# A change to a kernel

A Trainium2 kernel in Tile. Each change is traced through the code before it is run; then its result is given, and at the end why.

## The inputs

From the reference program:

~~~python
D_MODEL = 1024
BATCH = 1
SEQ = 256
DEPTH = 2
HEAD_DIM = 64
BLOCK = 128
ROPE_THETA = 10000.0
EPS = 1e-6
A_HEADS = 8
IDX_HEADS = 4
IDX_DIM = 64
TOPK_MAX = 256
B_Q_HEADS = 8
B_KV_HEADS = 2
WINDOW = 128
C_HEADS = 8
A_WIDTH = A_HEADS * HEAD_DIM
B_WIDTH = B_Q_HEADS * HEAD_DIM
B_KV_WIDTH = B_KV_HEADS * HEAD_DIM
C_WIDTH = C_HEADS * HEAD_DIM
SPLIT_SIZES = (
    A_WIDTH, A_WIDTH, A_WIDTH, A_WIDTH,
    IDX_HEADS * IDX_DIM, IDX_DIM, IDX_HEADS,
    B_WIDTH, B_KV_WIDTH, B_KV_WIDTH, B_WIDTH,
    C_WIDTH, C_WIDTH, C_WIDTH, C_WIDTH,
    D_MODEL, D_MODEL, D_MODEL,
)
D_IN = int(sum(SPLIT_SIZES))
SPLIT_OFFSETS = [int(o) for o in np.cumsum(SPLIT_SIZES)[:-1]]
CTX_LEN = 256
GRID_W = 64
N_MIXERS = 4
GROUP_W = D_MODEL // N_MIXERS
D_MIX = GROUP_W * N_MIXERS
HG_DK = 64
HG_DV = 64
HG_HEADS = GROUP_W // HG_DV
HG_CHUNK = 64
GA_HEADS = GROUP_W // HEAD_DIM
GA_KV = GA_HEADS // 2
DF_V = 64
DF_QK = DF_V // 2
DF_HEADS = GROUP_W // DF_V
WN_KV = WN_HEADS // 2
def setup_inputs(seed=0):
    out = dict(first_inputs(seed))
    for name, value in second_inputs(seed + 1).items():
        if name != "x":
            out[name + "_2"] = value
    return out
def setup_inputs(seed=0):
    import zlib
    import numpy as np
    out = dict(_drawn_inputs(seed))
    spreads = {}
    factors = {'norm_g': 8.0,
     'b_ada': 7.13,
     'sinks': 8.0,
     'w_br_a': 3.265,
     'w_br_b': 3.764,
     'final_g': 2.832,
     'ctx_2': 4.631,
     'b_ada_2': 8.0,
     'hg_lb_logits_2': 8.0,
     'hg_norm_g_2': 45.002,
     'ga_q_norm_g_2': 8.0,
     'ga_k_norm_g_2': 22.012,
     'df_lambda_2': 8.0,
     'df_subln_g_2': 64.0,
     'wn_sink_2': 64.0}
    for name, (base, spread) in spreads.items():
        noise = np.random.default_rng([zlib.crc32(name.encode()), seed]).standard_normal(out[name].shape)
        drawn = base * np.exp(spread * noise) if base else spread * noise
        out[name] = __import__('jax').numpy.asarray(drawn.astype(out[name].dtype))
    for name, factor in factors.items():
        out[name] = (out[name] * factor).astype(out[name].dtype)
    return out
~~~

## The kernel

This version passes the check below. Parts that the changes do not touch are left out, as marked.

~~~python
import math
from collections import deque
from contextlib import ExitStack
import concourse.bass as bass
import concourse.tile as tile
from concourse import mybir
F32 = mybir.dt.float32
F32R = mybir.dt.float32r
BF = mybir.dt.bfloat16
U8 = mybir.dt.uint8
AF = mybir.ActivationFunctionType
OP = mybir.AluOpType
AX = mybir.AxisListType
NEG = -1.0e30
FILL = -3.0e38
TAKEN = -3.3e38
TAKEN_TH = -3.2e38
EPS = 1e-6
LN_EPS = 1e-5
ALPHA = 4.0 ** 0.25
OFF1 = dict(aq=0, ak=512, av=1024, ag=1536, idx=2048, bq=2372, bkv=2884, bg=3140,
            cq=3652, ck=4164, cv=4676, cg=5188, ma=5700, mb=6724, mc=7748)
def _ap(t, base, dims):
    return bass.AP(tensor=t.tensor, offset=base.offset,
                   ap=[[base.ap[0][0], base.ap[0][1]]] + [list(d) for d in dims])
def _flat(t):
    n = len(t.shape)
    ax = "abcd"[:n - 1]
    return t.rearrange("p " + " ".join(ax) + " -> p (" + " ".join(ax) + ")")
_CF = (("cfill", (128,)), ("ctri", (128,)), ("cs64", (2, 2, 64)),
       ("cs32", (2, 2, 32)), ("dmask", (4,)))
_COLS = 188
_CB = (("identb", (128,), BF), ("bandm", (3, 128), BF), ("gmask", (5, 32), U8), ("gmask32", (128,), U8),
       ("gmask64", (128,), U8))
class Halves:
    def __init__(self, ts):
        self.ts = ts
    def __getitem__(self, i):
        _, k = i[:2]
        if isinstance(k, int):
            return self.ts[k // 4][(i[0], k % 4) + tuple(i[2:])]
        h = k.start // 4
        return self.ts[h][(i[0], slice(k.start - 4 * h, k.stop - 4 * h)) + tuple(i[2:])]
    def parts(self):
        return [(t, slice(4 * h, 4 * h + 4)) for h, t in enumerate(self.ts)]
def _parts(t):
    return t.parts() if isinstance(t, Halves) else [(t, slice(0, 8))]
class Net:
    BUFS = {"th": 3, "pe": 3, "ro": 3, "rstd": 1, "score": 1, "adas": 1, "cs": 1, "rc": 1, "g1": 1, "g2": 1, "g4": 1}
    def __init__(self, ctx, tc, I, out, dbg=None):
        self.tc, self.nc, self.I, self.out = tc, tc.nc, I, out
        self.dbg = dbg or (lambda *a: None)
        pool = lambda name, bufs, **k: ctx.enter_context(tc.tile_pool(name=name, bufs=bufs, **k))
        self.const = pool("const", 1)
        self.keep = pool("keep", 1)
        self.wr = pool("wr", 3)
        self.wh = pool("wh", 4)
        self.wl = pool("wl", 4)
        self.wk = pool("wk", 2)
        self.dram = pool("dram", 1, space=bass.MemoryType.DRAM)
        ps = bass.MemoryType.PSUM
        self.pj = pool("pj", 3, space=ps)
        self.lg = pool("lg", 2, space=ps)
        self.tr = pool("tr", 2, space=ps)
        self.py = pool("py", 1, space=ps)
        self.bg = deque()
        self.due = self.rate = 0.0
        self.spare = None
        self.nspare = 0
    def K(self, name, shape, dt=F32, tag=None):
        return self.keep.tile(shape, dt, name=name, tag=tag or name)
    def W(self, name, shape, dt=F32, tag=None):
        tag = tag or name
        return self.wk.tile(shape, dt, name=name, tag=tag, bufs=self.BUFS.get(tag))
    def P(self, pool, shape, dt=F32):
        return pool.tile(shape, dt, name="ps")
    def halves(self, name):
        return Halves([self.K(name + t, [128, 4, 256], tag=t) for t in ("t3a", "t3b")])
    def pair(self, name, tags):
        return tuple(self.K(name + s, [128, 8, 256], F32R, tag=t) for s, t in zip("hl", tags))
    def mm(self, o, l, r, start=True, stop=True):
        self.nc.tensor.matmul(o, l, r, start=start, stop=stop, skip_group_check=True)
    def T(self, o, i):
        n = i.shape[0]
        self.nc.tensor.transpose(o, i, self.ident[:n, :n])
    def split(self, h, l, x, eng="s"):
        if eng == "s":
            self.nc.scalar.activation(h, x, AF.Copy)
        else:
            self.nc.vector.tensor_copy(h, x)
        self.nc.vector.tensor_tensor(l, x, h, op=OP.subtract)
    def load_consts(self):
        nc, I, C = self.nc, self.I, self.const
        cols = C.tile([128, _COLS], F32, name="cols")
        nc.sync.dma_start(out=cols, in_=I["cols"])
        self.colB, self.colA = cols[:, 24:120], cols[:, 120:188]
        self.sel4 = C.tile([128, 128], F32, name="sel4")
        self.ones = C.tile([128, 128], F32, name="ones")
        self.mhalf = C.tile([128, 8], F32, name="mhalf")
        self.cs = C.tile([128, 8, 32], F32, name="cs")
        nc.vector.memset(self.cs, 0.0)
        th = self.W("cth", [128, 24], tag="af")
# ... lines 103 to 112 left out
    def load_cs1(self):
        cs1 = self.const.tile([128, 2, 2, 64], F32, name="cs1")
        self.nc.sync.dma_start(out=cs1, in_=self.I["cs1"])
        self.cs1 = cs1
    def more_consts(self):
        nc, I, C, V = self.nc, self.I, self.const, self.nc.vector
        cf = C.tile([128, sum(math.prod(n) for _, n in _CF)], F32, name="cf")
# ... lines 120 to 122 left out
        rows = C.tile([128, 280], F32, name="rows")
# ... lines 124 to 129 left out
        for name, shape in _CF:
# ... lines 131 to 137 left out
        for name, shape, dt in _CB:
            n = math.prod(shape)
            t = C.tile([128, n], dt, name="c_" + name)
# ... lines 141 to 145 left out
        self.nones = C.tile([128, 128], F32, name="nones")
        V.memset(self.nones, -1.0)
        self.nsink1 = C.tile([128, 16], F32, name="nsink1")
        V.tensor_scalar(self.nsink1, self.sink1, -1.0, None, op0=OP.mult)
        self.nsink2 = C.tile([128, 8], F32, name="nsink2")
# ... lines 151 to 154 left out
        sm = C.tile([128, 4], F32, name="lamsm")
        V.tensor_reduce(sm, pr, axis=AX.X, op=OP.add)
        nc.scalar.activation(sm, sm, AF.Exp)
        self.nlam = C.tile([128, 2], F32, name="nlam")
# ... lines 159 to 165 left out
        m = C.tile([128, 4], F32, name="lbm")
        V.tensor_tensor(m, lb[:, 0], lb[:, 1], op=OP.max)
        e = C.tile([128, 2, 4], F32, name="lbe")
# ... lines 169 to 173 left out
        lbs = C.tile([128, 2, 4], F32, name="lbs")
# ... lines 175 to 177 left out
        self.fB = C.tile([128, 2, 4], F32, name="fB")
        self.fA = C.tile([128, 2, 4], F32, name="fA")
        V.tensor_scalar(self.fB, lbs, -0.5, 0.5, op0=OP.mult, op1=OP.add)
        V.tensor_tensor(self.fA, self.fB, lbs, op=OP.add)
    def raw(self, ap, k0, c0, n, spare=False):
        if spare and self.spare:
            w = self.K("wsp", [128, 4, 256], tag=self.spare[self.nspare % len(self.spare)])
            self.nspare += 1
        else:
            w = self.wr.tile([128, 4, 256], F32, name="wr", tag="wr")
        self.nc.sync.dma_start(out=w[:, :, :n], in_=ap[k0 * 128:k0 * 128 + 512, c0:c0 + n].rearrange(
            "(k p) n -> p k n", p=128))
        return w
    def wtile(self, ap, c0, n=256, kt=8, pre=None):
        hs, ls = [], []
        for k in range(0, kt, 4):
            r = pre[k // 4] if pre else self.raw(ap, k, c0, n)
            h = self.wh.tile([128, 4, 256], F32R, name="wh", tag="wh")
            l = self.wl.tile([128, 4, 256], F32R, name="wl", tag="wl")
            self.split(h[:, :, :n], l[:, :, :n], r[:, :, :n])
            hs.append(h)
            ls.append(l)
        return tuple(lambda k, c=slice(0, n), t=t: t[k // 4][:, k % 4, c] for t in (hs, ls))
    def after_tile(self):
        self.due += self.rate
        while self.due >= 1 and self.bg:
            self.due -= 1
            self.bg.popleft()()
    def fill(self, n, tags):
        keep, self.spare = self.spare, tags
        for _ in range(min(n, len(self.bg))):
            self.bg.popleft()()
        self.spare = keep
    def proj_tok(self, w, n, u):
        p = self.P(self.pj, [128, 2, 256])
        for t in range(2):
            ts = slice(t * 128, t * 128 + 128)
            for k in range(8):
                for i, (a, b) in enumerate(((0, 0), (1, 0), (0, 1))):
                    self.mm(p[:, t, :n], u[a][:, k, ts], w[b](k), start=k == 0 and i == 0,
                            stop=k == 7 and i == 2)
        return p
    def proj_ch(self, w, u, kt=8):
        p = self.P(self.pj, [128, 2, 256])
        for j in range(2):
            cs = slice(j * 128, j * 128 + 128)
            for k in range(kt):
                for i, (a, b) in enumerate(((0, 0), (1, 0), (0, 1))):
                    self.mm(p[:, j, :], w[b](k, cs), u[a][:, k, :], start=k == 0 and i == 0,
                            stop=k == kt - 1 and i == 2)
        return p
    def ada(self, l, blk):
# ... lines 230 to 233 left out
        mod = self.const.tile([128, 24, nv], F32, name=f"mod{blk}{l}")
        def load(n):
            return [self.raw(wa, k, n * 256, 256, True) for k in (0, 4)]
# ... lines 237 to 253 left out
        return mod, [lambda ws=None, n=n: job(n, ws) for n in range(12)], load
    def chan_sum(self, x, square=False):
        p = self.P(self.lg, [128, 512])
        for k in range(8):
            if square and k % 2 == 0:
                q = self.W("th", [128, 2, 256])
                self.nc.scalar.activation(q, x[:, k:k + 2], AF.Square)
            g = 32 * (k % 4)
            self.mm(p[g:g + 32, :256], self.ones[:, :32], q[:, k % 2] if square else x[:, k], start=k < 4, stop=k >= 4)
        sb = self.W("cs", [128, 256])
        self.nc.scalar.activation(sb, p[:, :256], AF.Copy)
        return sb
    def mean_row(self, x):
        sb = self.chan_sum(x)
        p = self.P(self.lg, [128, 512])
        self.mm(p[:, :256], self.sel4, sb)
        return p[:, :256]
    def rstd_row(self, x, eps):
        V = self.nc.vector
# ... lines 273 to 286 left out
    def log_exp(self, ins):
        with self.tc.issue_after(ins.ins):
            p = self.nc.scalar.preload_act_table_set("natural_log_exp_and_others")
        return self.tc.issue_after(p.ins)
    def rstd_small(self, r, ss):
        self.nc.vector.tensor_scalar(r, ss, 1.0 / 64, EPS, op0=OP.mult, op1=OP.add)
        self.nc.gpsimd.tensor_tensor(r, r, self.mhalf[:, :r.shape[1]], op=OP.pow)
    def rope(self, dst, src, H, cs, D=64, axial=False, dup=False):
        V = self.nc.vector
        n = H * D
        src = src[:, :, :n]
# ... lines 298 to 320 left out
        else:
            V.tensor_tensor(dst, t1, b, op=OP.add)
    def tok_to_ch(self, dst, src, scale=1.0, n=2):
        p = self.P(self.tr, [128, 2, 2, 128])
        for j in range(n):
            for t in range(2):
                self.T(p[:, j, t], src[:, t, 128 * j:128 * j + 128])
        self.nc.scalar.activation(dst, p[:, :n].rearrange("p j t n -> p j (t n)"), AF.Copy, scale=scale)
    def probs(self, hs, L, logits, nm, ss, nsink=None):
        nc = self.nc
        nh = len(hs)
        p = self.P(self.lg, [128, nh, L])
        logits(p)
        sl = slice(hs[0], hs[-1] + 1, hs[1] - hs[0] if nh > 1 else 1)
        nmx = nm[:, sl]
        nc.vector.tensor_reduce(nmx, p, axis=AX.X, op=OP.max, negate=True)
        if nsink is not None:
            nc.vector.tensor_tensor(nmx, nmx, nsink[:, sl], op=OP.min)
        e = self.W("pe", [128, nh, L])
        for j, h in enumerate(hs):
            nc.scalar.activation(e[:, j, :], p[:, j, :], AF.Exp, bias=nm[:, h:h + 1], accum_out=ss[:, h:h + 1])
        return e
    def p_times_v(self, e, hs, L, y, v):
        nst = L // 128
        p = self.P(self.tr, [128, 4, 128])
        ef = e.rearrange("p h (s c) -> p (h s) c", c=128)
        nb = ef.shape[1]
        for b in range(nb):
            self.T(p[:, b, :], ef[:, b, :])
        pt = self.W("pt", [128, 4, 128])
        self.nc.scalar.activation(pt[:, :nb], p[:, :nb], AF.Copy)
        for j, h in enumerate(hs):
            for s in range(nst):
                self.mm(y[:, h, :], pt[:, j * nst + s, :], v(h, s), start=s == 0, stop=s == nst - 1)
    def softmax_scale(self, nm, ss, H, sink=None):
        nc = self.nc
        if sink is not None:
            es = self.W("es", [128, 8])[:, :H]
            nc.vector.tensor_tensor(es, nm, sink, op=OP.add)
            nc.scalar.activation(es, es, AF.Exp)
            nc.vector.tensor_tensor(ss, ss, es, op=OP.add)
        r = self.W("rec", [128, 8])[:, :H]
        nc.vector.reciprocal(r, ss)
        return r
    def y_scale(self, y, r, H, tag=None):
        ysb = self.K("ys", [128, H, 64], tag=tag) if tag else self.W("ysb", [128, H, 64])
        self.nc.vector.tensor_tensor(ysb, y, r[:, :, None].to_broadcast([128, H, 64]), op=OP.mult)
        return ysb
    def stat(self, name):
        return self.W(name, [128, 8])
    def gate_silu(self, dst, p):
        nc = self.nc
        th = self.W("th", [128, 2, 256])
        nc.scalar.activation(th, p, AF.Tanh, scale=0.5)
        nc.vector.scalar_tensor_tensor(dst, th, 1.0, p, op0=OP.add, op1=OP.mult)
    def affine_split(self, h, l, x, scale, bias, r=None):
        V = self.nc.vector
        for k in range(8):
            t = self.W("af", [128, 256])
            if r is None:
                V.tensor_scalar(t, x[:, k], scale[:, k:k + 1], None, op0=OP.mult)
            else:
                V.scalar_tensor_tensor(t, x[:, k], scale[:, k:k + 1], r, op0=OP.mult, op1=OP.mult)
            self.nc.scalar.activation(h[:, k], t, AF.Identity, bias=bias[:, k:k + 1])
            V.scalar_tensor_tensor(l[:, k], t, bias[:, k:k + 1], h[:, k], op0=OP.add, op1=OP.subtract)
    def block1(self, l, xT, mod, pre):
        nc, V, A = self.nc, self.nc.vector, self.nc.scalar
        wi = self.I["w_in"][l]
        r = self.rstd_row(xT, EPS)
        g1 = self.W("g1", [128, 8])
# ... lines 391 to 395 left out
        if l == 1:
            self.fill(4, ["a4", "a5", "a6", "g1", "g2", "g3", "t3a", "t3b"])
        def tiles(nm, n):
            for i in range(n):
                yield i, self.wtile(wi, OFF1[nm] + 256 * i)
                self.after_tile()
# ... lines 402 to 405 left out
        ro = self.W("ro", [128, 2, 4, 64])
# ... lines 407 to 413 left out
        ro = self.W("ro", [128, 2, 4, 64])
# ... lines 415 to 417 left out
        for t in range(2):
            L = 128 * (t + 1)
            S = self.W("score", [128, 256])[:, :L]
# ... lines 421 to 441 left out
        for nm, dst, sc in (("aq", aqT, 0.125), ("ak", akT, 1.0)):
# ... lines 443 to 451 left out
        gT = {m: self.K("g" + m, [128, 4, 256], tag=t) for m, t in (("a", "g1"), ("b", "g2"), ("c", "g3"))}
        Y = {m: tuple(self.K("y" + m + s, [128, 4, 256], F32R, tag=t) for s, t in zip("hl", tg))
             for m, tg in (("a", ("a1", "a2")), ("c", ("a4", "a5")), ("b", ("a7", "a3")))}
        def gate(m):
            for i, w in tiles(m + "g", 2):
                self.gate_silu(gT[m][:, 2 * i:2 * i + 2], self.proj_ch(w, u))
# ... lines 458 to 461 left out
        for nm, dst, sc in (("cq", cqT, 0.125), ("ck", ckT, 1.0)):
# ... lines 463 to 489 left out
        acc = self.K("mga", [128, 8, 256], tag="at")
        for mi, m in enumerate("acb"):
            thm = self.K("thm", [128, 8, 256], tag=("t1", "t2")[mi % 2])
            for i, w in tiles("m" + m, 4):
# ... lines 494 to 496 left out
            for n in range(4):
                cs = slice(2 * n, 2 * n + 2)
                p = self.proj_ch(self.wtile(self.I["w_br_" + m][l], 256 * n, kt=4), Y[m], kt=4)
                t = acc[:, cs] if m == "a" else self.W("th", [128, 2, 256])
                V.scalar_tensor_tensor(t, thm[:, cs], 1.0, p, op0=OP.add, op1=OP.mult)
                if m != "a":
                    V.tensor_tensor(acc[:, cs], acc[:, cs], t, op=OP.add)
                if m == "b":
                    self.split(mg[0][:, cs], mg[1][:, cs], acc[:, cs])
                if n % 2:
                    self.after_tile()
        g4 = self.W("g4", [128, 8])
        V.tensor_scalar(g4, mod[:, 16:24, 0], 0.25, None, op0=OP.mult)
        for n in range(4):
            w = self.wtile(self.I["w_out"][l], 256 * n)
            p = self.proj_ch(w, mg)
            for j in range(2):
                k = 2 * n + j
                V.scalar_tensor_tensor(xT[:, k], p[:, j], g4[:, k:k + 1], xT[:, k], op0=OP.mult, op1=OP.add)
            self.after_tile()
        self.dbg(f"x{l}", xT)
    def finish1(self, ys, gT, Y):
        for t in range(2):
            p = self.P(self.tr, [128, 4, 128])
            src = ys[t].rearrange("p h d -> p (h d)")
            for j in range(4):
                self.T(p[:, j, :], src[:, 128 * j:128 * j + 128])
            ts = slice(t * 128, t * 128 + 128)
            y = self.W("th", [128, 4, 128])
            self.nc.vector.tensor_tensor(y, p, gT[:, :, ts], op=OP.mult)
            self.split(Y[0][:, :, ts], Y[1][:, :, ts], y)
    def causal_softmax(self, H, tags, qT, kT, v, mask, sink=None, nsink=None):
        ys = []
        for t in range(2):
            L = 128 * (t + 1)
            nh = 512 // L
            nm, ss = self.stat("nm"), self.stat("ss")
            y = self.P(self.py, [128, H, 64])
            m = mask(t)
            for g in range(H // nh):
                h0 = g % 2 + 2 * nh * (g // 2)
                hs = list(range(h0, h0 + 2 * nh, 2))
                def logits(p):
                    for j, h in enumerate(hs):
                        b = 64 * (h % 2)
                        self.mm(p[:, j, :], qT[b:b + 64, h // 2, t * 128:t * 128 + 128], kT(h)[:, :L],
                                start=j == 0, stop=False)
                    self.mm(p, self.identb, m[:, None, :L].to_broadcast([128, nh, L]), start=False, stop=True)
                e = self.probs(hs, L, logits, nm, ss, nsink)
                self.p_times_v(e, hs, L, y, v)
            r = self.softmax_scale(nm, ss, H, sink)
            ys.append(self.y_scale(y, r, H, tags[t]))
        return ys
    def stick(self, qT, kT, v, g, Y):
        nc, V, A = self.nc, self.nc.vector, self.nc.scalar
        sl = [(slice(None), slice(None), slice(128 * s, 256)) for s in range(2)]
        for q in range(2):
            es = self.K("ste", [128, 4, 2, 256], tag="at")
            for a in range(2):
                b = 64 * a
                ps = []
                x = self.K("stx", [128, 768], tag=("s3", "n2")[a])
                xs = [x[:, :512].rearrange("p (j t) -> p j t", j=2), x[:, 512:].rearrange("p (j t) -> p j t", j=2)]
                for s in range(2):
                    p = self.P(self.lg, [128, 2, 256])
                    for j in range(2):
                        c = 2 * q + j
                        self.mm(p[:, j, 128 * s:], kT[b:b + 64, c, s * 128:s * 128 + 128],
                                qT[b:b + 64, c, 128 * s:], start=j == 0, stop=False)
                    self.mm(p[:, :, 128 * s:128 * s + 128], self.identb,
                            self.bandm[:, 0:1].to_broadcast([128, 2, 128]), start=False, stop=True)
                    ps.append(p)
                    ins = A.activation(xs[s], p[sl[s]], AF.Abs)
                with self.log_exp(ins):
                    A.activation(x, x, AF.Exp, scale=-1.0)
                    A.activation(x, x, AF.Ln, bias=1.0)
                for s in range(2):
                    V.scalar_tensor_tensor(xs[s], ps[s][sl[s]], 0.0, xs[s], op0=OP.max, op1=OP.add)
                for s in range(2):
                    self.mm(ps[s][sl[s]], self.ctri, xs[s], start=False, stop=True)
                    if s == 0:
                        self.mm(ps[0][sl[1]], self.nones, xs[1], start=False, stop=True)
                    A.activation(es[:, 2 * a + s][sl[s]], ps[s][sl[s]], AF.Exp)
            y = self.P(self.py, [128, 2, 256])
            for j in range(2):
                for s in range(2):
                    for a in range(2):
                        h = 2 * (2 * q + j) + a
                        self.mm(y[64 * a:64 * a + 64, j, 128 * s:], v[:, s, 64 * h:64 * h + 64],
                                es[:, 2 * a + s, j, 128 * s:], start=s == 0, stop=s == 1)
            yt = self.W("th", [128, 2, 256])
            V.tensor_tensor(yt, y, g[:, 2 * q:2 * q + 2], op=OP.mult)
            self.split(Y[0][:, 2 * q:2 * q + 2], Y[1][:, 2 * q:2 * q + 2], yt)
    def mod_cols(self, g, b, mod, v):
        V = self.nc.vector
# ... lines 592 to 603 left out
    def residual(self, n, r, g, b, name):
        V = self.nc.vector
# ... lines 606 to 618 left out
        d = self.dram.tile([128, 8, 256], F32, name=name)
# ... lines 620 to 622 left out
    def norm_layer(self, x):
        V = self.nc.vector
        s = self.mean_row(x)
        for k in range(0, 8, 2):
            V.scalar_tensor_tensor(x[:, k:k + 2], s[:, None, :].to_broadcast([128, 2, 256]), -1.0 / 1024,
                                   x[:, k:k + 2], op0=OP.mult, op1=OP.add)
        return self.rstd_row(x, LN_EPS)
    def forget(self, l, d, p, FT, KT):
        V = self.nc.vector
        th = self.W("th", [128, 2, 256])
        self.nc.scalar.activation(th, p, AF.Tanh, scale=0.5)
        for c in range(2):
            i = 2 * d + c
            V.tensor_scalar(FT[:, 1 - d, c], th[:, c], self.fB[:, l, i:i + 1], self.fA[:, l, i:i + 1],
                            op0=OP.mult, op1=OP.add)
        V.tensor_scalar(KT[:, d], FT[:, 1 - d], -0.5, 0.5, op0=OP.mult, op1=OP.add)
    def gla(self, FT, KT, QT, out, state, S0, v, atag, ytag):
        nc, V, A = self.nc, self.nc.vector, self.nc.scalar
        if out:
# ... lines 642 to 645 left out
        def rhs(h, t0, w, b):
            a = QT[64 * (h % 2):64 * (h % 2) + 64, 0, h // 2, t0:t0 + 1]
            return _ap(QT, a, [[2 * b, w // (2 * b)], [512 + b, 2], [1, b]])
        def small(lhs, rh, first, mask):
            for a in range(2):
# ... lines 651 to 659 left out
                else:
                    V.copy_predicated(cmp_[:, a].rearrange("p c t n -> p (c t) n"),
                                      mask[:, None, :].to_broadcast([128, 4, 32]),
                                      p.rearrange("p c t n -> p (c t) n"))
        def diag_view(a, base, st):
            return _ap(att, att[:, 0, a, 0, base:base + 1], [[256, 2], [st, 2], [1, 128]])
        if out:
# ... lines 667 to 712 left out
        if state:
# ... lines 714 to 727 left out
            for a in range(2):
                r = slice(64 * a, 64 * a + 64)
                A.activation(ns[r, :, r], p[r, :, r], AF.Copy)
        if not out:
            return None, ns
        y = self.P(self.py, [128, 2, 4, 64])
        for t in range(2):
            first = True
            if S0 is not None:
                for d in range(2):
                    for ct in range(2):
                        self.mm(y[:, t, 2 * ct:2 * ct + 2], QT[:, 1 - d, ct, 128 * t:128 * t + 128],
                                S0[:, 2 * d + ct], start=first, stop=False)
                        first = False
            for h in range(4):
                for s in range(2):
                    self.mm(y[:, t, h], att[:, s, h % 2, h // 2, 128 * t:128 * t + 128],
                            v(s, h // 2)[:, 64 * (h % 2):64 * (h % 2) + 64], start=first, stop=h == 3 and s == 1)
                    first = False
        y = y.rearrange("p t h d -> p (t h) d")
        ss = self.sumsq(y)
        r = self.W("rec", [128, 8])
        self.rstd_small(r, ss)
        return self.y_scale(y, r, 8, ytag), ns
    def sumsq(self, y):
        sq = self.W("th", [128, 8, 64])
        self.nc.scalar.activation(sq, y, AF.Square)
        ss = self.W("ssq", [128, 8])
        self.nc.vector.tensor_reduce(ss, sq, axis=AX.X, op=OP.add)
        return ss
    def gqa(self, qT, kT, k0, L, v, ytag, masks=None, sink=None, nsink=None):
        nh = 512 // L
        nm, ss = self.stat("nm"), self.stat("ss")
        y = self.P(self.py, [128, 8, 64])
        for t in range(2):
            ts = slice(4 * t, 4 * t + 4)
            for g in range(4 // nh):
                hs = [g] if nh == 1 else [g, g + 2]
                def logits(p):
                    for j, h in enumerate(hs):
                        b = 64 * (h % 2)
                        self.mm(p[:, j, :], qT[b:b + 64, h // 2, t * 128:t * 128 + 128],
                                kT[b:b + 64, h // 2, k0:k0 + L], start=j == 0, stop=masks is None)
                    if masks is not None:
                        m, st = masks[t]
                        self.mm(p[:, :, 128 * st:128 * st + 128], self.identb, m, start=False, stop=True)
                e = self.probs(hs, L, logits, nm[:, ts], ss[:, ts], nsink)
                self.p_times_v(e, hs, L, y[:, ts], v)
        if sink is not None:
            for t in range(2):
                ts = slice(4 * t, 4 * t + 4)
                es = self.W("es", [128, 8])[:, :4]
                self.nc.vector.tensor_tensor(es, nm[:, ts], sink, op=OP.add)
                self.nc.scalar.activation(es, es, AF.Exp)
                self.nc.vector.tensor_tensor(ss[:, ts], ss[:, ts], es, op=OP.add)
        return self.y_scale(y, self.softmax_scale(nm, ss, 8), 8, ytag)
    def diff(self, l, qT, kT, k0, L, v, ytag):
        V = self.nc.vector
        y = self.P(self.py, [128, 8, 64])
        r = self.W("rec", [128, 8])
        for t in range(2):
            nm, ss = self.stat("nm"), self.stat("ss")
            for h in range(4):
                qz = self.W("qz", [128, 2, 128])
                ct = h // 2
                mo = 2 * (h % 2)
                V.tensor_tensor(qz, qT[:, ct:ct + 1, t * 128:t * 128 + 128].to_broadcast([128, 2, 128]),
                                self.dmask[:, mo:mo + 2, None].to_broadcast([128, 2, 128]), op=OP.mult)
                es = []
                for ms in ([[0], [1]] if L == 512 else [[0, 1]]):
                    def logits(p):
                        for j, m in enumerate(ms):
                            self.mm(p[:, j, :], qz[:, m], kT[:, ct, k0:k0 + L])
                    e = self.probs([2 * h + m for m in ms], L, logits, nm, ss)
                    es += [e[:, j, :] for j in range(len(ms))]
                c = self.W("dc", [128, 1])
                V.reciprocal(c, ss[:, 2 * h + 1:2 * h + 2])
                V.scalar_tensor_tensor(c, ss[:, 2 * h:2 * h + 1], self.nlam[:, l:l + 1], c, op0=OP.mult, op1=OP.mult)
                V.scalar_tensor_tensor(es[0], es[1], c, es[0], op0=OP.mult, op1=OP.add)
                self.p_times_v(es[0][:, None, :], [0], L, y[:, 4 * t + h:4 * t + h + 1], lambda _, s, h=h: v(h, s))
            V.reciprocal(r[:, 4 * t:4 * t + 4], ss[:, 0:8:2])
        sq = self.sumsq(y)
        V.tensor_tensor(sq, sq, r, op=OP.mult)
        V.tensor_tensor(sq, sq, r, op=OP.mult)
        self.rstd_small(sq, sq)
        V.tensor_tensor(r, r, sq, op=OP.mult)
        return self.y_scale(y, r, 8, ytag)
    def finish2(self, ys, g, gain=None):
        V = self.nc.vector
        p = self.P(self.tr, [128, 2, 2, 128])
        src = ys.rearrange("p (t h) d -> p t (h d)", t=2)
        for j in range(2):
            for t in range(2):
                self.T(p[:, j, t], src[:, t, 128 * j:128 * j + 128])
        p = p.rearrange("p j t n -> p j (t n)")
        if gain is None:
            V.tensor_tensor(g, p, g, op=OP.mult)
        else:
            V.scalar_tensor_tensor(g, p, gain, g, op0=OP.mult, op1=OP.mult)
    def qk_gain(self, l):
        V = self.nc.vector
        out = []
        for g in (self.gq, self.gk):
# ... lines 831 to 833 left out
            for tt in range(2):
                V.tensor_tensor(t[:, tt, 0], self.cs64[:, tt, 0], gl, op=OP.mult)
                V.tensor_tensor(t[:, tt, 1].rearrange("p (b a d) -> p b a d", b=2, a=2),
                                self.cs64[:, tt, 1].rearrange("p (b a d) -> p b a d", b=2, a=2), gs, op=OP.mult)
            out.append(t)
        return out
    def block2(self, l, R, H, mod, context_done):
        nc, V, A = self.nc, self.nc.vector, self.nc.scalar
        wi = self.I["w_in_2"][l]
        st = ("c", "x")
        qs = st if l == 0 else ("x",)
        si = {"x": 0, "c": 1}
        key = {s: slice(256 * si[s], 256 * si[s] + 256) for s in st}
# ... lines 847 to 849 left out
        G, ys, FT, KT, QT, ai, S0 = {}, {}, {}, {}, {}, {}, {}
# ... lines 851 to 854 left out
        def streams(w, ss, act):
            for s in ss:
                act(s, w)
            self.after_tile()
        def gate(m):
            streams(self.wtile(wi, 2816 + 256 * m), qs, lambda s, w: self.gate_silu(
                G[s][:, 2 * m:2 * m + 2], self.proj_ch(w, H[s])))
# ... lines 862 to 874 left out
        def scan(s):
            ys["A", s], S0[s] = self.gla(FT[s], KT[s], QT[s], s in qs, s == "c", S0["c"] if s == "x" else None,
                                         lambda tt, c: ai[s][:, tt, 128 * c:128 * c + 128], tag["at" + s], tag["A" + s])
# ... lines 878 to 890 left out
        def q_b(s, w):
            xn = normed(self.proj_tok(w, 256, H[s]), 4)
            ro = self.W("ro", [128, 2, 4, 64])
            if s == "x":
                self.rope(ro, xn, 4, csq, axial=True)
            else:
                V.tensor_tensor(ro, xn.rearrange("p t (h d) -> p t h d", d=64),
                                self.gq[:, None, None, 64 * l:64 * l + 64].to_broadcast([128, 2, 4, 64]), op=OP.mult)
            self.tok_to_ch(qB[:, si[s]], f2(ro), 0.125)
        def kv_b(s, w):
            p = self.proj_tok(w, 256, H[s])
            A.activation(vB[:, 2 * si[s]:2 * si[s] + 2], p[:, :, 128:], AF.Copy)
            xn = normed(p, 2)
            ro = self.W("ro", [128, 2, 4, 64])
            rk = ro.rearrange("p t (k a) d -> p t k a d", a=2)
            if s == "x":
                self.rope(rk, xn, 2, csk, axial=True, dup=True)
            else:
                for t in range(2):
                    V.tensor_tensor(rk[:, t], xn[:, t].rearrange("p (k d) -> p k d", k=2)[:, :, None]
                                    .to_broadcast([128, 2, 2, 64]),
                                    self.gk[:, None, None, 64 * l:64 * l + 64].to_broadcast([128, 2, 2, 64]), op=OP.mult)
            self.tok_to_ch(kB[:, :, key[s]], f2(ro))
        def mixer_b(s):
            k0, L = k0L[s]
            vo = 2 * si[s]
            ys["B", s] = self.gqa(qB[:, si[s]], kB, k0, L,
                                  lambda h, q: vB[:, vo + q, 64 * (h // 2):64 * (h // 2) + 64], tag["B" + s])
        def qk_c(s, w, dst):
            p = self.proj_tok(w, 256, H[s])
            ro = self.W("ro", [128, 2, 4, 64])
            if s == "x":
                self.rope(f2(ro).rearrange("p t (h d) -> p t h d", d=32), p, 8, self.cs32, D=32, axial=True)
            else:
                A.activation(f2(ro), p, AF.Copy)
            self.tok_to_ch(dst, f2(ro))
        def mixer_c(s):
            k0, L = k0L[s]
            vo = 2 * si[s]
            ys["C", s] = self.diff(l, qC[:, si[s]], kC, k0, L, lambda h, q: vC[:, vo + q, 64 * h:64 * h + 64],
                                   tag["C" + s])
        def q_d(s, w):
            p = self.proj_tok(w, 256, H[s])
            ro = self.W("ro", [128, 2, 4, 64])
            if s == "x":
                self.rope(ro, p, 4, self.cs64, axial=True)
            else:
                A.activation(f2(ro), p, AF.Copy)
            self.tok_to_ch(qD[:, si[s]], f2(ro), 0.125)
        def kv_d(s, w):
            p = self.proj_tok(w, 256, H[s])
            A.activation(vD[:, 2 * si[s]:2 * si[s] + 2], p[:, :, 128:], AF.Copy)
            ro = self.W("ro", [128, 2, 4, 64])
            rk = ro.rearrange("p t (k a) d -> p t k a d", a=2)
            if s == "x":
                self.rope(rk, p, 2, self.cs64, axial=True, dup=True)
            else:
                for t in range(2):
                    A.activation(rk[:, t], p[:, t, :128].rearrange("p (k d) -> p k d", k=2)[:, :, None]
                                 .to_broadcast([128, 2, 2, 64]), AF.Copy)
            self.tok_to_ch(kD[:, :, key[s]], f2(ro))
        def mixer_d(s):
            k0, L = k0L[s]
            vo = 2 * si[s]
            ys["D", s] = self.gqa(qD[:, si[s]], kD, k0, L,
                                  lambda h, q: vD[:, vo + q, 64 * (h // 2):64 * (h // 2) + 64], tag["D" + s],
                                  masks=[(self.bandm[:, 1], 1), (self.bandm[:, 2], 0)] if s == "x" else None,
                                  sink=self.sink2[:, 4 * l:4 * l + 4], nsink=self.nsink2[:, 4 * l:4 * l + 4])
        sub = self.W("sub", [128, 1])
        V.tensor_scalar(sub, self.colA[:, 58 + l:59 + l], 1.0 - self.lam_init[l], None, op0=OP.mult)
        gains = {"A": self.colA[:, 56 + l:57 + l], "B": None, "C": sub, "D": None}
        def finish(s):
            for i, m in enumerate("ABCD"):
                self.finish2(ys[m, s], G[s][:, 2 * i:2 * i + 2], gains[m])
        g2 = self.W("g2", [128, 8, 2])
        V.tensor_scalar(g2, mod[:, 16:24], 0.5, None, op0=OP.mult)
        def output(s):
            Y = self.pair("y" + s, {"x": ("uh", "ul"), "c": ("t1", "t2")}[s])
            for k in range(0, 8, 2):
                self.split(Y[0][:, k:k + 2], Y[1][:, k:k + 2], G[s][:, k:k + 2])
            X = self.K("Xx", [128, 8, 256], tag="xT") if s == "x" else self.halves("X")
            for t, ks in _parts(X):
                nc.sync.dma_start(out=t, in_=R[s][:, ks])
            for n in range(4):
                w = self.wtile(self.I["w_out_2"][l], 256 * n)
                p = self.proj_ch(w, Y)
                for j in range(2):
                    k = 2 * n + j
                    V.scalar_tensor_tensor(X[:, k], p[:, j], g2[:, k, si[s]:si[s] + 1], X[:, k],
                                           op0=OP.mult, op1=OP.add)
                self.after_tile()
# ... lines 982 to 985 left out
        vB = self.K("vB", [128, 4, 128], tag=tag["vB"])
        for ss in first:
# ... lines 988 to 1009 left out
        vD = self.K("vD", [128, 4, 128], tag="s3")
# ... lines 1011 to 1031 left out
def build(ctx, tc, I, out, dbg=None):
    N = Net(ctx, tc, I, out, dbg)
    nc = N.nc
    def flush(left=0):
        while len(N.bg) > left:
            N.bg.popleft()()
# ... lines 1038 to 1041 left out
    N.ident = N.const.tile([128, 128], F32, name="ident")
# ... lines 1043 to 1060 left out
    X = N.halves("cT")
    for t, ks in X.parts():
        nc.sync.dma_start(out=t, in_=I["ctx_2"][:, ks])
    H, R = {}, {}
    def stream(l, s, x, r, g, b, mod):
        H[s] = N.pair("h" + s, {"x": ("uh", "ul"), "c": ("t1", "t2")}[s])
        sc, bi = N.mod_cols(g, b, mod, 0 if s == "x" else 1)
        N.affine_split(H[s][0], H[s][1], x, sc, bi, r)
        if s == "x" or l == 0:
            R[s] = N.residual(x, r, g, b, f"res{s}{l}")
# ... lines 1071 to 1076 left out
    def context_done(x, r):
        flush()
        stream(1, "c", x, r, *ln(0), nmod)
# ... lines 1080 to 1088 left out
_INS = ["w_ada", "w_in", "w_br_a", "w_br_b", "w_br_c", "w_out", "w_in_2", "w_out_2", "w_ada_2"]
# ... lines 1090 to 1103 left out
def _constants():
# ... lines 1105 to 1108 left out
    def table(cos_ang, dim, signs):
        a = cos_ang.astype(np.float64)
        c, s = np.cos(a).astype(f), (np.sin(a).astype(f) * signs).astype(f)
        return np.ascontiguousarray(np.stack([c, s], 1).reshape(2, 128, 2, dim).transpose(1, 0, 2, 3))
# ... lines 1113 to 1115 left out
    for dim in (64, 32):
        d = dim // 2
        inv = np.power(10000.0, -np.arange(0, d, 2) / d).astype(f)
        row, col = np.repeat(np.arange(4, dtype=f), 64), np.tile(np.arange(64, dtype=f), 4)
        r, c = row[:, None] * inv, col[:, None] * inv
        out[f"cs{dim}"] = table(np.concatenate([r, r, c, c], 1), dim,
                                np.tile(np.repeat([-1, 1], d // 2), 2).astype(f))
    p, q = i[:, None], i[None, :]
    add = lambda ok: np.where(ok, 0.0, NEG)
# ... lines 1125 to 1137 left out
def kernel(**inputs):
# ... lines 1139 to 1143 left out
    I = {n: nc.dram_tensor(n, a.shape, mybir.dt.from_np(a.dtype), kind="ExternalInput").ap()
         for n, a in arrays.items()}
    out = nc.dram_tensor("out", (128, 8, 256), F32, kind="ExternalOutput").ap()
# ... lines 1147 to 1152 left out
~~~

## The check

Each version is built for the chip and then run in the instruction-level simulator with its race detector on. The run must end, and the outputs must be finite and agree with the reference within bounds. A version can fail by a data race, a semaphore race, a deadlock, NaN or inf, wrong values, a read of memory that it has not written, or a refusal by the build. The simulator fills memory that was never written with NaN and refuses most reads of bytes that still belong to an earlier tile. Tile gives a tile its slot at its first write; tiles of one tag take their slots in the order in which the code first writes them, while other ready work may be reordered; a deadlock over slots is found when the kernel is built.

## Change 1, to the kernel above

~~~diff
--- before.py
+++ after.py
@@ -46,7 +46,7 @@
 def _parts(t):
     return t.parts() if isinstance(t, Halves) else [(t, slice(0, 8))]
 class Net:
-    BUFS = {"th": 3, "pe": 3, "ro": 3, "rstd": 1, "score": 1, "adas": 1, "cs": 1, "rc": 1, "g1": 1, "g2": 1, "g4": 1}
+    BUFS = {"th": 3, "pe": 3, "ro": 2, "rt2": 1, "pt": 4, "rstd": 1, "score": 1, "adas": 1, "cs": 1, "rc": 1, "g1": 1, "g2": 1, "g4": 1}
     def __init__(self, ctx, tc, I, out, dbg=None):
         self.tc, self.nc, self.I, self.out = tc, tc.nc, I, out
         self.dbg = dbg or (lambda *a: None)
@@ -517,35 +517,59 @@
         self.dbg(f"x{l}", xT)
     def finish1(self, ys, gT, Y):
         for t in range(2):
-            p = self.P(self.tr, [128, 4, 128])
-            src = ys[t].rearrange("p h d -> p (h d)")
-            for j in range(4):
-                self.T(p[:, j, :], src[:, 128 * j:128 * j + 128])
             ts = slice(t * 128, t * 128 + 128)
             y = self.W("th", [128, 4, 128])
-            self.nc.vector.tensor_tensor(y, p, gT[:, :, ts], op=OP.mult)
+            self.nc.vector.tensor_tensor(y, ys[t], gT[:, :, ts], op=OP.mult)
             self.split(Y[0][:, :, ts], Y[1][:, :, ts], y)
+    def weights_t(self, e, hs, L, nm, ss, sink=None):
+        nc = self.nc
+        sl = slice(hs[0], hs[-1] + 1, hs[1] - hs[0] if len(hs) > 1 else 1)
+        if sink is not None:
+            es = self.W("es", [128, 8])[:, sl]
+            nc.vector.tensor_tensor(es, nm[:, sl], sink[:, sl], op=OP.add)
+            nc.scalar.activation(es, es, AF.Exp)
+            nc.vector.tensor_tensor(ss[:, sl], ss[:, sl], es, op=OP.add)
+        r = self.W("rec", [128, 8])
+        nc.vector.reciprocal(r[:, sl], ss[:, sl])
+        for j, h in enumerate(hs):
+            nc.vector.tensor_scalar(e[:, j], e[:, j], r[:, h:h + 1], None, op0=OP.mult)
+        p = self.P(self.tr, [128, 4, 128])
+        ef = e.rearrange("p h (s c) -> p (h s) c", c=128)
+        nb = ef.shape[1]
+        for b in range(nb):
+            self.T(p[:, b, :], ef[:, b, :])
+        pt = self.W("pt", [128, 4, 128])
+        nc.scalar.activation(pt[:, :nb], p[:, :nb], AF.Copy)
+        return pt
     def causal_softmax(self, H, tags, qT, kT, v, mask, sink=None, nsink=None):
         ys = []
         for t in range(2):
             L = 128 * (t + 1)
-            nh = 512 // L
+            nh, nst = 512 // L, t + 1
             nm, ss = self.stat("nm"), self.stat("ss")
-            y = self.P(self.py, [128, H, 64])
+            y = self.P(self.py, [128, 4, 128])
             m = mask(t)
-            for g in range(H // nh):
-                h0 = g % 2 + 2 * nh * (g // 2)
-                hs = list(range(h0, h0 + 2 * nh, 2))
-                def logits(p):
-                    for j, h in enumerate(hs):
-                        b = 64 * (h % 2)
-                        self.mm(p[:, j, :], qT[b:b + 64, h // 2, t * 128:t * 128 + 128], kT(h)[:, :L],
-                                start=j == 0, stop=False)
-                    self.mm(p, self.identb, m[:, None, :L].to_broadcast([128, nh, L]), start=False, stop=True)
-                e = self.probs(hs, L, logits, nm, ss, nsink)
-                self.p_times_v(e, hs, L, y, v)
-            r = self.softmax_scale(nm, ss, H, sink)
-            ys.append(self.y_scale(y, r, H, tags[t]))
+            for g in range(0, H // nh, 2):
+                pts = []
+                for a in range(2):
+                    h0 = a + nh * g
+                    hs = list(range(h0, h0 + 2 * nh, 2))
+                    def logits(p):
+                        for j, h in enumerate(hs):
+                            b = 64 * (h % 2)
+                            self.mm(p[:, j, :], qT[b:b + 64, h // 2, t * 128:t * 128 + 128], kT(h)[:, :L],
+                                    start=j == 0, stop=False)
+                        self.mm(p, self.identb, m[:, None, :L].to_broadcast([128, nh, L]), start=False, stop=True)
+                    e = self.probs(hs, L, logits, nm, ss, nsink)
+                    pts.append(self.weights_t(e, hs, L, nm, ss, sink))
+                for j in range(nh):
+                    for s in range(nst):
+                        for a in range(2):
+                            h = a + nh * g + 2 * j
+                            self.mm(y[64 * a:64 * a + 64, h // 2], v(h, s), pts[a][:, j * nst + s],
+                                    start=s == 0, stop=s == nst - 1)
+            ys.append(self.K("ys", [128, 4, 128], tag=tags[t]))
+            self.nc.scalar.activation(ys[t], y, AF.Copy)
         return ys
     def stick(self, qT, kT, v, g, Y):
         nc, V, A = self.nc, self.nc.vector, self.nc.scalar
@@ -756,31 +780,32 @@
         self.nc.vector.tensor_reduce(ss, sq, axis=AX.X, op=OP.add)
         return ss
     def gqa(self, qT, kT, k0, L, v, ytag, masks=None, sink=None, nsink=None):
-        nh = 512 // L
-        nm, ss = self.stat("nm"), self.stat("ss")
-        y = self.P(self.py, [128, 8, 64])
+        nh, nst = 512 // L, L // 128
+        y = self.P(self.py, [128, 2, 256])
         for t in range(2):
-            ts = slice(4 * t, 4 * t + 4)
-            for g in range(4 // nh):
-                hs = [g] if nh == 1 else [g, g + 2]
-                def logits(p):
+            nm, ss = self.stat("nm"), self.stat("ss")
+            for c in range(2):
+                pts = {}
+                for hs in ([[2 * c, 2 * c + 1]] if nh == 2 else [[2 * c], [2 * c + 1]]):
+                    def logits(p):
+                        for j, h in enumerate(hs):
+                            b = 64 * (h % 2)
+                            self.mm(p[:, j, :], qT[b:b + 64, c, t * 128:t * 128 + 128], kT[b:b + 64, c, k0:k0 + L],
+                                    start=j == 0, stop=masks is None)
+                        if masks is not None:
+                            m, st = masks[t]
+                            self.mm(p[:, :, 128 * st:128 * st + 128], self.identb, m, start=False, stop=True)
+                    e = self.probs(hs, L, logits, nm, ss, nsink)
+                    pt = self.weights_t(e, hs, L, nm, ss, sink)
                     for j, h in enumerate(hs):
-                        b = 64 * (h % 2)
-                        self.mm(p[:, j, :], qT[b:b + 64, h // 2, t * 128:t * 128 + 128],
-                                kT[b:b + 64, h // 2, k0:k0 + L], start=j == 0, stop=masks is None)
-                    if masks is not None:
-                        m, st = masks[t]
-                        self.mm(p[:, :, 128 * st:128 * st + 128], self.identb, m, start=False, stop=True)
-                e = self.probs(hs, L, logits, nm[:, ts], ss[:, ts], nsink)
-                self.p_times_v(e, hs, L, y[:, ts], v)
-        if sink is not None:
-            for t in range(2):
-                ts = slice(4 * t, 4 * t + 4)
-                es = self.W("es", [128, 8])[:, :4]
-                self.nc.vector.tensor_tensor(es, nm[:, ts], sink, op=OP.add)
-                self.nc.scalar.activation(es, es, AF.Exp)
-                self.nc.vector.tensor_tensor(ss[:, ts], ss[:, ts], es, op=OP.add)
-        return self.y_scale(y, self.softmax_scale(nm, ss, 8), 8, ytag)
+                        pts[h % 2] = pt[:, j * nst:j * nst + nst]
+                for s in range(nst):
+                    for a in range(2):
+                        self.mm(y[64 * a:64 * a + 64, c, 128 * t:128 * t + 128], v(c, s), pts[a][:, s],
+                                start=s == 0, stop=s == nst - 1)
+        ys = self.K("ys", [128, 2, 256], tag=ytag)
+        self.nc.scalar.activation(ys, y, AF.Copy)
+        return ys
     def diff(self, l, qT, kT, k0, L, v, ytag):
         V = self.nc.vector
         y = self.P(self.py, [128, 8, 64])
@@ -814,6 +839,9 @@
         return self.y_scale(y, r, 8, ytag)
     def finish2(self, ys, g, gain=None):
         V = self.nc.vector
+        if len(ys.shape) == 3 and ys.shape[2] == 256:
+            V.tensor_tensor(g, ys, g, op=OP.mult)
+            return
         p = self.P(self.tr, [128, 2, 2, 128])
         src = ys.rearrange("p (t h) d -> p t (h d)", t=2)
         for j in range(2):
@@ -915,7 +943,7 @@
             k0, L = k0L[s]
             vo = 2 * si[s]
             ys["B", s] = self.gqa(qB[:, si[s]], kB, k0, L,
-                                  lambda h, q: vB[:, vo + q, 64 * (h // 2):64 * (h // 2) + 64], tag["B" + s])
+                                  lambda c, q: vB[:, vo + q, 64 * c:64 * c + 64], tag["B" + s])
         def qk_c(s, w, dst):
             p = self.proj_tok(w, 256, H[s])
             ro = self.W("ro", [128, 2, 4, 64])
@@ -953,7 +981,7 @@
             k0, L = k0L[s]
             vo = 2 * si[s]
             ys["D", s] = self.gqa(qD[:, si[s]], kD, k0, L,
-                                  lambda h, q: vD[:, vo + q, 64 * (h // 2):64 * (h // 2) + 64], tag["D" + s],
+                                  lambda c, q: vD[:, vo + q, 64 * c:64 * c + 64], tag["D" + s],
                                   masks=[(self.bandm[:, 1], 1), (self.bandm[:, 2], 0)] if s == "x" else None,
                                   sink=self.sink2[:, 4 * l:4 * l + 4], nsink=self.nsink2[:, 4 * l:4 * l + 4])
         sub = self.W("sub", [128, 1])
~~~

### Trace

1. Hunks in order.
 - `BUFS`: tag `ro` 3→2, `rt2` 2→1 (pool default 2), `pt` 2→4.
 - `finish1`: the transposes into `tr` go; `ys[t]` is multiplied by `gT` directly.
 - `weights_t` (new): tags `es`, `rec`, `pt`; scales `e` in place, transposes it into a `tr` bank, copies to `pt`.
 - `causal_softmax`: `y` becomes [128, 4, 128] in `py`; heads go in even/odd pairs; `y` is written transposed, with `v` stationary.
 - `gqa`: `y` becomes [128, 2, 256]; `hs` changes from `[g, g + 2]` to `[2 * c, 2 * c + 1]` when `nh == 2`; `nm`, `ss` are per `t`.
 - `finish2`: a branch on `ys.shape[2] == 256`.
 - `mixer_b`, `mixer_d`: the `v` lambdas take `c` in place of `h`.

2. Space. `pt` is 4·128·4 = 2048 bytes per partition, so two more slots add 4096. `ro` is 2·4·64·4 = 2048, so it gives back 2048. `rt2` is written in `rope`, partly left out, and gives back one slot of unknown size. Growth is at most 2 KiB and no total can be formed; nothing here points to a refusal.

3. Does `ro` with two slots lock? In `q_b`, `kv_b`, `qk_c`, `q_d` and `kv_d` each `ro` is read by the following `tok_to_ch`, before the next call writes another. In `block1` two are visible with partly omitted lines between. No printed chain holds three at once. The `rope` body for `rt2` is left out.

4. `weights_t` operands. For causal t=0, a=1: `hs` = [1,3,5,7], `sl` = slice(1, 8, 2), four columns. `ss[:, sl]` was written by the four `accum_out` activations in `probs`, and `nm[:, sl]` by its reduce. `r[:, sl]` is written by the reciprocal, then `r[:, h:h + 1]` is read only at those h. No unwritten column is touched. `e` is [128, 4, 128]; `ef` has nb = 4; the four transposes fill one 2 KiB bank. With t=1, `e` is [128, 2, 256], nb = 4 again, and block j·2+s is head j, key block s, matching `pts[a][:, j * nst + s]`. In `gqa`, the sink slice has four columns and `sl` stays below 4. Tile orders these accesses. Closed.

5. Causal head coverage. t=0: nh=4, `range(0, 2, 2)` gives g=0; h = a+2j covers 0..7. t=1: nh=2, `range(0, 4, 2)` gives g=0, 2; h = a+2g+2j covers 0..3 and 4..7. All eight once. Logits pair only one parity in a bank: `h0 = a + nh * g` with step 2, so b is constant, either 0 or 64, within one `p`.

6. Do the causal `y` groups wipe each other? For one j at t=1 the order is (s0,a0), (s0,a1), (s1,a0), (s1,a1). a=0 writes partitions 0-63, a=1 writes 64-127. The Trainium skill's PSUM page says a `first_mm` clears bits only in the bank × quadrants written, so the a=1 start spares a=0's open group. The next j starts after both groups finished, and clearing bits keeps data. Both use K = 128, so they differ in column tile only, which that page permits in one bank. Closed.

7. Is the transposed result correct? `v(h, s)` is [128 keys, 64], `pt` is [128 keys, 128 queries], so out is [64, 128], on partitions 64a with chunk h//2. The removed transposes put channel 64h+d at chunk h//2, partition 64(h%2)+d. The same layout, so `finish1`'s product agrees. Normalising `e` before the product equals scaling after it. The ScalarE copy of `y` to SBUF is legal.

8. `gqa` output. `y[64a.., c, 128t..]` puts head 2c+a at chunk c, tokens 128t. The old `finish2` transposed (h d) into chunk j with heads 2j, 2j+1: agrees. `v(c, q)` takes columns 64c, the old 64(h//2). `finish2` sends only [128, 2, 256] to the new branch; A and C give [128, 8, 64]. Closed.

9. `gqa` logits with nh = 2. `hs` is now [0, 1] for c=0 and [2, 3] for c=1. In the loop `b = 64 * (h % 2)`:
 - j=0, h=0: b=0; operands `qT[0:64, 0, ...]`, `kT[0:64, 0, ...]`, row tile 0; output `p[:, 0, :]`, bytes 0-1023 of the bank, 128 partitions, start=True.
 - j=1, h=1: b=64; operands at partitions 64-127, row tile 64; output `p[:, 1, :]`, bytes 1024-2047 of the same bank, all four quadrants, start=False.
 Previously `[g, g + 2]` gave equal h % 2, hence one row tile per bank. Is anything between the two matmuls? No instruction: they are consecutive on TensorE, with the mask matmul absent or later.

10. Does queue order suffice? The tensor engine page says matmuls whose row groups differ run concurrently, starting about 4 ns apart. The PSUM page says different row tiles may not access one PSUM bank at the same time and that software must synchronise them; measured pairs in one bank × quadrant raise the collision error. Tile gives two TensorE instructions on one bank queue order only, and row tiles are its stated exception. Two 256-column writes thus overlap with no wait. Disjoint columns do not help, since the conflict is per bank × quadrant.

11. Is nh = 2 ever run? The `k0L` lines are left out. However `nh = 512 // L`, and `diff`, fed from the same `k0L`, has an `else [[0, 1]]` branch for L other than 512. `key["c"]` spans 256 columns, and `qs = st if l == 0` runs the context stream as queries in layer 0. Context attending to 256 keys gives L = 256 and nh = 2 in `mixer_b("c")` and `mixer_d("c")`. `diff` uses zero-masked full-height `qz` there, so its two maps share one K = 128 tile and avoid this conflict.

12. The x stream with L = 512 has one head per `p`; its even and odd heads use separate `lg` banks. The mask matmul has K = 128 in the same bank, as in causal softmax; it spans both row groups, so it cannot run beside a half-height tile.

13. Weighing: layout, accumulation, slots and statistics close. What remains is step 9's pair: row tiles 0 and 64 writing one bank back to back in the context stream's `gqa`. The values could still come out right in program order, so the first report should be the bank conflict from the race detector. It is met on every schedule where L = 256, which rests on the unseen `k0L`, strongly implied.

Verdict before the run: it fails with a data race (chance of passing: 9 in 100).

### Result

The version failed with a data race.

~~~text
PsumBankConflict: PSUM bank conflict (core 0): PE WRITE(ps_10298) and the earlier PE WRITE(ps_10298) both use PSUM bank 3, partitions 0-31, and nothing orders them: the earlier instruction is PE instruction #6694 and engine PE is only synchronized with PE instructions through #6637. PSUM collision: two Tensor Engine matmuls from different row tiles (stationary operands at SBUF partitions 0 and 64, tiling mode 64x128) write the same PSUM bank quadrant (partitions 0-127 and 0-127) without ordering. The PE array runs different row tiles of one tiling mode concurrently; on trn2 this is NRT error 1004 (PSUM_COLLISION) at 4 or more fp32 columns per matmul and silently wrong sums at 1-2 columns.
Prior Instruction I-10299 :  PE Matmult out=[dt.float32@ps_10298_set:[[512, 128], [1, 256]]] in=[dt.float32@kB_8303_set+256:[[1024, 64], [1, 256]], dt.float32@qB_8302_set+512:[[1024, 64], [1, 128]]] start_tensor_calc=True stop_tensor_calc=True tile_size=(64, 128) tile_position=(0, 0) 
Current Instruction I-10300 :  PE Matmult out=[dt.float32@ps_10298_set+256:[[512, 128], [1, 256]]] in=[dt.float32@kB_8303_set+65792:[[1024, 64], [1, 256]], dt.float32@qB_8302_set+66048:[[1024, 64], [1, 128]]] start_tensor_calc=False stop_tensor_calc=True tile_size=(64, 128) tile_position=(64, 0) 
~~~

## Trying a fix

Step 9 found this pair: I-10299 and I-10300 are heads 0 and 1 at tile positions (0, 0) and (64, 0), writing both halves of bank 3. `gqa` must pair heads of equal parity, as `causal_softmax` does, serving both mixers B and D.

~~~diff
--- before.py
+++ after.py
@@ -785,12 +785,12 @@
         for t in range(2):
             nm, ss = self.stat("nm"), self.stat("ss")
-            for c in range(2):
+            for cs in ([[0, 1]] if nh == 2 else [[0], [1]]):
                 pts = {}
-                for hs in ([[2 * c, 2 * c + 1]] if nh == 2 else [[2 * c], [2 * c + 1]]):
+                for hs in [[2 * c + a for c in cs] for a in range(2)]:
                     def logits(p):
                         for j, h in enumerate(hs):
                             b = 64 * (h % 2)
-                            self.mm(p[:, j, :], qT[b:b + 64, c, t * 128:t * 128 + 128], kT[b:b + 64, c, k0:k0 + L],
-                                    start=j == 0, stop=masks is None)
+                            self.mm(p[:, j, :], qT[b:b + 64, h // 2, t * 128:t * 128 + 128],
+                                    kT[b:b + 64, h // 2, k0:k0 + L], start=j == 0, stop=masks is None)
                         if masks is not None:
                             m, st = masks[t]
@@ -799,9 +799,10 @@
                     pt = self.weights_t(e, hs, L, nm, ss, sink)
                     for j, h in enumerate(hs):
-                        pts[h % 2] = pt[:, j * nst:j * nst + nst]
-                for s in range(nst):
-                    for a in range(2):
-                        self.mm(y[64 * a:64 * a + 64, c, 128 * t:128 * t + 128], v(c, s), pts[a][:, s],
-                                start=s == 0, stop=s == nst - 1)
+                        pts[h] = pt[:, j * nst:j * nst + nst]
+                for c in cs:
+                    for s in range(nst):
+                        for a in range(2):
+                            self.mm(y[64 * a:64 * a + 64, c, 128 * t:128 * t + 128], v(c, s), pts[2 * c + a][:, s],
+                                    start=s == 0, stop=s == nst - 1)
         ys = self.K("ys", [128, 2, 256], tag=ytag)
         self.nc.scalar.activation(ys, y, AF.Copy)
~~~

With L = 256 the banks hold heads [0, 2] and [1, 3], so each keeps one row tile; with L = 512 the order is unchanged. Two `pt` tiles are live against four slots, and no tile grows. The stride-two slices of `nm`, `ss` and `sink` match uses in the causal path. Each chunk's `y` groups still finish before the next chunk starts. The remaining risk is a later fault that the stop at I-10300 hid. Chance of passing: 88 in 100.

The patched version passed the check.

The run confirms that the regrouped heads clear the check and that nothing behind the conflict fails it. It was not run on a chip. The patch cures the fault: each two-head score tile of `gqa` in PSUM is now written from one row tile, so no ordering is added. Equal parity is one cure and not, as the try's "must" has it, the only one: a PSUM tile for each head would also have kept the row tiles apart. What it gives up when `nh == 2` is that chunk 0's products follow both score tiles instead of one. Transposed output and slot counts stay. The run tested the two hunks together only.

## Why change 1 failed

The deciding rule is in the Trainium skill's PSUM page and in the message: different row tiles may not write one bank at the same time, and software must order them. Queue order does not, because different row groups run concurrently. The kernel before the change was protected by `hs = [g] if nh == 1 else [g, g + 2]`, which kept one parity per bank. The fault is real on a chip too: that page measured error 1004 for such pairs at 4 or more columns.

The trace in hindsight. Steps 9 and 10 decided it. The result settles step 11, which inferred from partly omitted lines (`k0L` is not printed) that `nh == 2` is run: the reported outputs are 256 columns wide, so L = 256 occurred. Step 11 named both `mixer_b("c")` and `mixer_d("c")`; the message shows only the `kB`/`qB` pair, so it says nothing of the other. Step 3 left the `ro` and `rt2` slots partly open on omitted lines; the patched version keeps both settings, so under the check they do not lock. The trace named no second fault.

To carry over. When heads are regrouped so that several matmuls of K = 64 or less share a PSUM tile, check that those that write the same quadrants of a bank take their operands from the same start partition, or give each row tile a PSUM tile of its own; the TensorE queue alone does not keep apart the writes of different row tiles of one tiling mode.
